# A change to a kernel

A Trainium2 kernel in raw Bass. Each change is traced through the code before it is run; then its result is given, and at the end why.

## The inputs

From the reference program:

~~~python
D_MODEL = 1024
BATCH = 1
SEQ = 512
DEPTH = 1
DEC_BATCH = 8
DEC_SEQ = 1
PAST_LEN = 4096
PAGE_SIZE = 128
D_A = D_MODEL
H_A = 8
DK_A = D_A // H_A
DV_A = D_A // H_A
D_B = D_MODEL
P_B = 64
H_B = D_B // P_B
N_STATE = 128
G_B = 2
CONV_W = 4
D_CONV_A = 2 * D_A
D_CONV_B = D_B + 2 * G_B * N_STATE
D_MIX = D_A + D_B
SPLIT_SIZES = (D_A, D_A, D_A, D_A, H_A, H_A, D_B, D_CONV_B, H_B)
D_PROJ = sum(SPLIT_SIZES)
CHUNK = 128
PEER_HEADS = 8
N_KEYS = 128
N_EXPERTS = N_KEYS * N_KEYS
D_KEY = 256
PEER_TOPK = 16
PEER_BLOCK = 256
EPS = 1e-6
kernel_name = 'hymba_mlstm_ssd_peer_step'
~~~

The reference program's inputs, by name, type and shape:

~~~text
x_prompt: float32 [1, 512, 1024]
x_sample: float32 [8, 1, 1024]
c_prompt: float32 [1, 1024]
c_sample: float32 [8, 1024]
state_mlstm_c: float32 [1, 8, 8, 128, 128]
state_mlstm_n: float32 [1, 8, 8, 128]
state_mlstm_m: float32 [1, 8, 8]
state_mlstm_conv: float32 [1, 8, 3, 2048]
state_ssm: float32 [1, 8, 16, 64, 128]
state_ssm_conv: float32 [1, 8, 3, 1536]
w_ada: float32 [1, 1024, 6144]
b_ada: float32 [1, 6144]
norm1_g: float32 [1, 1024]
norm2_g: float32 [1, 1024]
w_in: float32 [1, 1024, 6688]
mlstm_gate_b: float32 [1, 2, 8]
conv_a_w: float32 [1, 4, 2048]
conv_a_b: float32 [1, 2048]
mlstm_norm_g: float32 [1, 1024]
conv_b_w: float32 [1, 4, 1536]
conv_b_b: float32 [1, 1536]
dt_bias: float32 [1, 16]
a_log: float32 [1, 16]
d_skip: float32 [1, 16]
ssm_norm_g: float32 [1, 1024]
w_out: float32 [1, 2048, 1024]
peer_w_query: float32 [1, 1024, 2048]
peer_sub_keys: float32 [1, 2, 128, 128]
peer_u: float32 [1, 16384, 1024]
peer_v: float32 [1, 16384, 1024]
final_norm_g: float32 [1024]
~~~

## The kernel

This version passes the check below. Parts that the changes do not touch are left out, as marked.

~~~python
from contextlib import ExitStack
import concourse.bass as bass
from concourse import mybir
F32 = mybir.dt.float32
F32R = mybir.dt.float32r
BF16 = mybir.dt.bfloat16
U32 = mybir.dt.uint32
ALU = mybir.AluOpType
ACT = mybir.ActivationFunctionType
AX_X = mybir.AxisListType.X
P = 128
D = 1024
KD = D // P
T = 512
B = 8
N = T + B
HN = N // 2
L = 128
NC = T // L
H_A = 8
# ... lines 21 to 24 left out
NQ, NK, NV, NO, NZ, NX = 0, 8, 16, 24, 32, 40
# ... lines 26 to 39 left out
        self.engine, self.sem, self.n = engine, sem, 0
# ... lines 41 to 44 left out
class Phase(ExitStack):
# ... lines 46 to 49 left out
    def sem(self, name):
        self.semaphores.append(self.nc.alloc_semaphore(name=name))
        return self.semaphores[-1]
# ... lines 53 to 56 left out
class Area:
    def __init__(self, nc, ctx, name, size):
        self.nc, self.name, self.views = nc, name, 0
        self.offset = -(-nc.sbuf_base // 32) * 32
        ctx.enter_context(nc.sbuf_tensor(name, [P, size], F32))
def carve(area, at, shape, dt=F32):
# ... lines 63 to 72 left out
        self.nc, self.S, self.cols = nc, S, cols
# ... lines 74 to 85 left out
        at = slice(first, first + n)
        return self.nc.vector.tensor_tensor(self.S.mod[:, at, :], bank[:, 0:9 * n].rearrange("p (c s) -> p c s", s=9),
                                            bcast(self.S.vec[:, V_BADA + first:V_BADA + first + n], 2, 9), ALU.add)
class Setup:
    BLOCKS = 4
    AT_X, AT_ROWS, AT_MROWS = 16384, 20480, 21760
    def __init__(self, nc, A, S, ctx, banks, pairs, XH, XL, x_dram):
        sem = ctx.sem
        self.nc, self.A, self.S, self.XH, self.XL, self.x_dram = nc, A, S, XH, XL, x_dram
# ... lines 95 to 102 left out
        self.ps = [banks[2], banks[3], pairs[0][:, 0, :], banks[0], banks[1], pairs[0][:, 1, :], pairs[1][:, 0, :], pairs[1][:, 1, :]]
# ... lines 104 to 135 left out
    def load_inputs(self, sp):
        A = self.A
        for tile, at, src in self.loads:
# ... lines 139 to 141 left out
        wv = A["w_ada"][0].rearrange("(k p) n -> p k n", p=P)
# ... lines 143 to 145 left out
        A, S = self.A, self.S
# ... lines 147 to 150 left out
        for at, col, n in ((0, IG0, 8), (32, IG0 + 8, 8), (64, DT0, 16)):
            sp.dma_start(S.wg[:, :, at:at + n], wi[:, :, col:col + n]).then_inc(self.small_in, 16)
        for row, src in enumerate((A["mlstm_gate_b"][0, 0], A["mlstm_gate_b"][0, 1])):
# ... lines 154 to 158 left out
        nc, S = self.nc, self.S
        own = Chain(pool, self.pool_own)
# ... lines 161 to 166 left out
        own(nc.gpsimd.affine_select(out=S.far[:, :], in_=S.far[:, :], compare_op=ALU.is_ge, fill=FAR,
                                    base=0, pattern=[[1, P]], channel_multiplier=-1))
    def vector(self, dve, own):
        nc, S, ps, V = self.nc, self.S, self.ps, self.nc.vector
# ... lines 171 to 219 left out
        nc, S, A = self.nc, self.S, self.nc.scalar.activation
# ... lines 221 to 227 left out
        own = Chain(act, self.act_own)
# ... lines 229 to 237 left out
        S, A = self.S, self.nc.scalar.activation
# ... lines 239 to 245 left out
    def keep_gates(self, act, own):
        act.wait_ge(self.gated, 1)
        for h in range(2):
            last = self.nc.scalar.activation(self.S.gate[:, h * HN:(h + 1) * HN], self.gate[h][0:96, 0:HN], ACT.Copy)
        own(last)
    def tensor(self, pe):
        nc, S, ps = self.nc, self.S, self.ps
# ... lines 253 to 290 left out
class Gates:
    def __init__(self, nc, S, R, O, ctx, spare, tail, banks):
        sem = ctx.sem
        self.nc, self.S, self.R, self.O, self.at = nc, S, R, O, 0
# ... lines 295 to 298 left out
        R.a, R.M = row(H_A), row(H_A)
        R.cum, R.dt = row(H_B), row(H_B)
# ... lines 301 to 314 left out
        self.acted, self.zeroed, self.rowed, self.columned, self.expanded, self.spread, self.act_own, self.pool_own, self.out_done = (
            sem(n + "_gate") for n in ("acted", "zeroed", "rowed", "columned", "expanded", "spread", "act_own", "pool_own", "out_done"))
# ... lines 317 to 321 left out
        own = Chain(pool, self.pool_own)
        own(self.nc.gpsimd.memset(self.pick, 0.0))
        for at in (0, 32):
# ... lines 325 to 328 left out
        nc, S, R = self.nc, self.S, self.R
# ... lines 330 to 340 left out
    def scalar(self, act, own, part):
        nc, S, R = self.nc, self.S, self.R
# ... lines 343 to 355 left out
        elif part == 2:
            act.wait_ge(self.rowed, 2)
            for t in (self.row["inter"], self.row["w"], self.row["em"], self.rw, self.re, self.va, self.vb[:, 0:12]):
                last = A(t, t, ACT.Exp, scale=-1.0)
# ... lines 360 to 364 left out
    def vector(self, dve, own, part):
        S, R, v = self.S, self.R, self.nc.vector
# ... lines 367 to 391 left out
        elif part == 3:
            for c in range(NC):
                at = slice(c * L, (c + 1) * L)
                last = slice((c + 1) * L - 1, (c + 1) * L)
# ... lines 396 to 434 left out
class Ssd:
    HG = 4
    SUBS = H_B // HG
    def __init__(self, nc, S, R, O, ctx, at, banks, z_in):
        sem = ctx.sem
        self.nc, self.S, self.R, self.O, self.z_in = nc, S, R, O, z_in
# ... lines 441 to 451 left out
        self.X = [view((P, NC, L)) for _ in range(2)]
        self.E = [view((P, NC, L)) for _ in range(2)]
        self.so = view((P, 2, P))
        self.a, self.cb, self.py, self.px = banks
# ... lines 456 to 459 left out
        nc, S, m, HG = self.nc, self.S, self.m, self.HG
# ... lines 461 to 534 left out
        S, m, V, HG = self.S, self.m, self.nc.vector, self.HG
# ... lines 536 to 566 left out
    def exponents(self, dve, s, h):
        S, m = self.S, self.m
# ... lines 569 to 572 left out
        for c in range(NC):
            last = self.nc.vector.scalar_tensor_tensor(out=self.X[n % 2][:, c, :], in0=self.cb[:, c * L:(c + 1) * L], scalar=S.cols[:, c, 4, n:n + 1],
# ... lines 575 to 591 left out
        S, m, V, HG = self.S, self.m, self.nc.vector, self.HG
# ... lines 593 to 609 left out
def front_phase(nc, A, S, R, O, XH, XL, x_dram):
    per = 2
    cols = per * P
    wv = A["w_in"][0].rearrange("(k p) n -> p k n", p=P)
# ... lines 614 to 625 left out
    before = lambda n, act: sum(1 for i in range(n) if on_act[i] == act)
# ... lines 627 to 631 left out
    with Phase(nc) as ctx:
        sb = lambda n, s, d=F32: ctx.enter_context(nc.sbuf_tensor(f"{n}_in", s, d))
        wb = [sb(f"wb{i}", [P, KD, cols]) for i in range(2)]
        wH = [sb(f"wH{i}", [P, KD, P], F32R) for i in range(2)]
        wL = [sb(f"wL{i}", [P, KD, P], F32R) for i in range(2)]
        y = sb("y", [P, 2, T])
        ps = [ctx.enter_context(nc.psum_tensor(f"ps{i}_in", [P, 2, 512], F32)) for i in range(2)]
        banks = [ctx.enter_context(nc.psum_tensor(f"bank{i}_in", [P, 512], F32)) for i in range(4)]
        w_in = [ctx.sem(f"w_in{i}_in") for i in range(2)]
        high, low, product, by_act, by_dve, own_s, convd, used = (ctx.sem(f"{n}_in") for n in ("high", "low", "product", "by_act", "by_dve", "dve_own", "convd", "used"))
        X = Ssd(nc, S, R, O, ctx, 0, banks, by_act)
# ... lines 643 to 654 left out
        def _(sp):
            B0.load_inputs(sp)
            for p in range(len(chunks) // per):
# ... lines 658 to 660 left out
                sp.dma_start(wb[p % 2][:, :, :], wv[:, :, at:at + cols]).then_inc(w_in[p % 2], 16)
# ... lines 662 to 668 left out
            sp.wait_ge(X.m["o_done"], 16 * Ssd.SUBS)
            sp.wait_ge(G.out_done, 32)
        @block.scalar
        def _(act):
            own = Chain(act, G.act_own)
            def move_high(n):
                if n % per == 0:
                    act.wait_ge(w_in[n // per % 2], 16 * (n // (2 * per) + 1))
                if n >= 2:
                    act.wait_ge(product, n - 1)
                nc.scalar.activation(wH[n % 2][:, :, :], wb[n // per % 2][:, :, n % per * P:(n % per + 1) * P], ACT.Identity).then_inc(high, 1)
# ... lines 680 to 683 left out
            for n, (_, slot, kind, _) in enumerate(chunks):
# ... lines 685 to 694 left out
                elif on_act[n]:
                    act.wait_ge(product, n + 1)
                    nc.scalar.activation(split(slot), ps[n % 2][:, :, 0:HN], kind).then_inc(by_act, 1)
# ... lines 698 to 705 left out
                for k in z_done.get(n - 1, ()):
                    act.wait_ge(X.m["t_out"], k + 1)
# ... lines 708 to 719 left out
        def _(pool):
            B0.pool(pool)
            for n in range(len(chunks)):
                pool.wait_ge(high, n + 1)
                nc.gpsimd.tensor_tensor(wL[n % 2][:, :, :], wb[n // per % 2][:, :, n % per * P:(n % per + 1) * P], wH[n % 2][:, :, :].bitcast(F32),
                                        ALU.subtract).then_inc(low, 1)
# ... lines 726 to 777 left out
        def _(dve):
            V = nc.vector
            own = Chain(dve, own_s)
            def conv(n, slot, raw, taps, stride, bias):
# ... lines 782 to 791 left out
                for j in (2, 1, 0):
                    d = 3 - j
                    last = V.scalar_tensor_tensor(out=yc[:, d:T], in0=x[:, 0:T - d], scalar=tap(j), in1=yc[:, d:T], op0=ALU.mult, op1=ALU.add)
                    if j:
                        own(last)
                last.then_inc(convd, 1)
# ... lines 798 to 800 left out
            for n, (_, slot, kind, how) in enumerate(chunks):
                if 2 * n in hooks:
                    X.vector(dve, own, *hooks[2 * n])
                if 2 * n + 1 in hooks:
                    X.vector(dve, own, *hooks[2 * n + 1])
# ... lines 806 to 808 left out
                if not on_act[n]:
                    dve.wait_ge(product, n + 1)
                    V.tensor_copy(split(slot), ps[n % 2][:, :, 0:HN]).then_inc(by_dve, 1)
# ... lines 812 to 816 left out
def mlstm_phase(nc, A, S, R, O):
    with Phase(nc) as ctx:
        sem = ctx.sem
# ... lines 820 to 823 left out
        kw = [sb(f"kw{i}", [P, NC, P]) for i in range(2)]
        X = [sb(f"x_ml{i}", [P, NC, L]) for i in range(2)]
        E = [sb(f"e_ml{i}", [P, NC, L]) for i in range(2)]
        C = sb("c_ml", [P, H_A, V1])
        ti = [sb(f"ti_ml{i}", [P, V1]) for i in range(2)]
        sq = [sb(f"sq_ml{i}", [P, NC, P]) for i in range(2)]
        den, r, mean, var = (sb(f"{n}_ml", [P, NC, H_A]) for n in ("den", "r", "mean", "var"))
        bank = lambda n: ctx.enter_context(nc.psum_tensor(n, [P, 512], F32))
        qk, st = ([bank(f"{n}{i}_ml") for i in range(2)] for n in ("qk", "st"))
# ... lines 833 to 835 left out
        row_bank = pm[:, 9 * MODS:9 * MODS + P]
        wm = [carve(R.wstage, 1024 * i, (P, KD, P)) for i in range(AHEAD)]
        mrows = [sb(f"mrows{i}_ml", [P, P]) for i in range(2)]
        tail_bank = [trk, trv, st[0], st[1]]
        wm_in = [sem(f"wm_in{i}_ml") for i in range(AHEAD)]
# ... lines 841 to 847 stand in the diff
        scored, turned, kv_ready, exps, xs, weighed, stepped, scaled_i, c_ready, num_ready = (
            sem(n + "_ml") for n in ("scored", "turned", "kv_ready", "exps", "xs", "weighed", "stepped", "scaled_i", "c_ready", "num_ready"))
        ones_set, squared, centred, var_ready, scored_var, rooted, factor, normed, hturned, hmoved, dve_own, act_own, n_out, o_done = (
            sem(n + "_ml") for n in ("ones_set", "squared", "centred", "var_ready", "scored_var", "rooted", "factor", "normed", "hturned", "hmoved", "dve_own", "act_own", "n_out", "out_done"))
        block = ctx.enter_context(nc.Block())
        q, k, v = (lambda h, c, s=s: S.proj[:, s + h, c * L:(c + 1) * L] for s in (NQ, NK, NV))
# ... lines 854 to 858 left out
        def _(pe):
            def prepare(h, part):
                if part == 0 and h >= 2:
                    pe.wait_ge(weighed, h - 1)
                if part < 2:
                    for c in (2 * part, 2 * part + 1):
                        nc.tensor.matmul(qk[h % 2][:, c * L:(c + 1) * L], k(h, c), q(h, c), start=True, stop=True)
                    if part == 1:
                        if h:
                            pe.wait_ge(xs, h)
# ... lines 869 to 874 left out
                for c in range(NC):
                    src, to = (k, trk) if part == 2 else (v, trv)
                    mm = nc.tensor.transpose(to[:, c * L:(c + 1) * L], src(h, c), S.ident[:, :])
                if part == 3:
                    mm.then_inc(turned, 1)
            def step(h, c):
# ... lines 881 to 883 left out
                nc.tensor.matmul(st[n % 2][:, 0:V1], X[h % 2][:, c, :], va[h % 2][:, c, :], start=True, stop=True)
# ... lines 885 to 887 left out
                nc.tensor.matmul(st[n % 2][:, 260:260 + V1], kw[h % 2][:, c, :], va[h % 2][:, c, :], start=True, stop=True).then_inc(stepped, 1)
# ... lines 889 to 919 left out
            def tails(g):
                if g >= 4:
                    pe.wait_ge(rowed, g - 3)
# ... lines 923 to 938 left out
        def _(act):
            own = Chain(act, act_own)
            def keys_values(h):
# ... lines 942 to 944 left out
                nc.scalar.activation(va[h % 2][:, :, 0:P], trv[:, :].rearrange("p (c l) -> p c l", c=NC), ACT.Copy)
                for c in range(NC):
                    last = nc.scalar.activation(kw[h % 2][:, c, :], trk[:, c * L:(c + 1) * L], ACT.Copy, scale=col(c, 2, h))
                last.then_inc(kv_ready, 1)
            def exponentials(h):
                act.wait_ge(xs, h + 1)
                nc.scalar.activation(E[h % 2][:, :, :], X[h % 2][:, :, :], ACT.Exp, scale=-1.0).then_inc(exps, 1)
            def modulation(c):
# ... lines 953 to 955 left out
                nc.scalar.activation(mrows[c % 2][:, :], row_bank, ACT.Copy).then_inc(mrows_out, 1)
            def high(h):
                act.wait_ge(hmoved, h + 1)
                nc.scalar.activation(prompt(R.aH, h), S.proj[:, NQ + h, 0:T], ACT.Copy).then_inc(a_high, 1)
            def square(f):
                act.wait_ge(centred, f + 1)
                if f >= 2:
                    act.wait_ge(var_ready, f - 1)
                nc.scalar.activation(sq[f % 2][:, :, :], head(f), ACT.Square).then_inc(squared, 1)
            def root(g):
                act.wait_ge(scored_var, g + 1)
                own(nc.scalar.activation(pair(var, g), pair(var, g), ACT.Ln))
# ... lines 968 to 974 stand in the diff
            for h in range(H_A):
                if h + 1 < H_A:
                    keys_values(h + 1)
                g = h // 2 - 1
                for c in range(NC):
                    n = NC * h + c
                    if c:
# ... lines 982 to 984 left out
                        nc.scalar.activation(ti[n % 2][:, :], st[n % 2][:, 130:130 + V1], ACT.Copy, scale=col(c, 1, h)).then_inc(scaled_i, 1)
# ... lines 986 to 994 left out
                if h >= 6:
                    act.wait_ge(turned, H_A)
                    for k in range(4 * (h - 6), 4 * (h - 6) + 4):
                        nc.scalar.activation(prompt(R.zH, k), S.proj[:, NZ + k, 0:T], ACT.Copy).then_inc(z_high, 1)
            square(6)
            square(7)
            act.wait_ge(sampled, 1)
            nc.scalar.activation(S.proj[:, 0:16, T:N], ys[:, 0:16, :], ACT.Silu)
# ... lines 1003 to 1017 stand in the diff
            v = nc.gpsimd
            def scale(f):
                pool.wait_ge(factor, f // 2 + 1)
                v.tensor_tensor(head(f), head(f), bcast(var[:, :, f], 2, P), ALU.mult).then_inc(normed, 1)
            def low(h):
                pool.wait_ge(a_high, h + 1)
                v.tensor_tensor(prompt(R.aL, h), S.proj[:, NQ + h, 0:T], prompt(R.aH, h).bitcast(F32), ALU.subtract).then_inc(a_low, 1)
            for lo, n, w, b, buf in ((0, 16, V_CAW, V_CAB, S.cbufa), (16, 12, V_CBW, V_CBB, S.cbufb)):
                o, t = ys[:, lo:lo + n, :], yt[:, lo:lo + n, :]
                bv = buf[:, :].rearrange("p (b j r) -> p j r b", b=B, j=3)
                own(v.tensor_tensor(o, S.raw[:, lo:lo + n, 3:11], bcast(S.vec[:, w + 3 * n:w + 4 * n], 2, B), ALU.mult))
# ... lines 1029 to 1037 left out
            for k in range(4):
                pool.wait_ge(z_high, k + 1)
                v.tensor_tensor(prompt(R.zL, k), S.proj[:, NZ + k, 0:T], prompt(R.zH, k).bitcast(F32), ALU.subtract).then_inc(z_low, 1)
            scale(4)
            scale(5)
            for k in range(4, KD):
                pool.wait_ge(z_high, k + 1)
# ... lines 1045 to 1059 stand in the diff
            V = nc.vector
            for i in range(2):
                last = V.memset(va[i][:, :, P:V1], 1.0)
            last.then_inc(ones_set, 1)
            V.memset(row_bank, 0.0).then_inc(cleared, 1)
            def exponents(h):
# ... lines 1066 to 1068 left out
                for c in range(NC):
                    last = V.scalar_tensor_tensor(out=X[h % 2][:, c, :], in0=mb[:, c * L:(c + 1) * L], scalar=col(c, 0, h),
                                                  in1=S.far[:, :], op0=ALU.subtract, op1=ALU.max)
                last.then_inc(xs, 1)
            def weigh(h):
                dve.wait_ge(exps, h + 1)
                V.tensor_tensor(X[h % 2][:, :, :], E[h % 2][:, :, :], qk[h % 2][:, :].rearrange("p (c l) -> p c l", c=NC), ALU.mult).then_inc(weighed, 1)
            def denominators(g):
                dve.wait_ge(num_ready, NC * (2 * g + 2))
                last = num[:, :, 2 * g:2 * g + 2, P]
                own(V.scalar_tensor_tensor(out=pair(den, g), in0=last, scalar=-1.0, in1=last, op0=ALU.mult, op1=ALU.max))
                own(V.tensor_tensor(pair(den, g), pair(den, g), S.cols[:, :, 3, 2 * g:2 * g + 2], ALU.max))
                V.reciprocal(pair(r, g), pair(den, g))
            def centre(f):
                own(V.reduce_sum(mean[:, :, f], head(f), AX_X))
                own(V.tensor_scalar(mean[:, :, f], mean[:, :, f], 1.0 / P, None, ALU.mult))
                V.tensor_tensor(head(f), head(f), bcast(mean[:, :, f], 2, P), ALU.subtract).then_inc(centred, 1)
            def variance(f):
                dve.wait_ge(squared, f + 1)
                V.reduce_sum(var[:, :, f], sq[f % 2][:, :, :], AX_X).then_inc(var_ready, 1)
            def scaled_variance(g):
                dve.wait_ge(var_ready, 2 * g + 2)
# ... lines 1091 to 1096 left out
            def take(f, bank_):
                dve.wait_ge(hturned, f + 1)
                V.scalar_tensor_tensor(out=S.proj[:, NQ + f, 0:T], in0=bank_[:, :], scalar=S.vec[:, V_GA + f:V_GA + f + 1],
                                       in1=S.proj[:, NO + f, 0:T], op0=ALU.mult, op1=ALU.mult).then_inc(hmoved, 1)
            exponents(0)
            weigh(0)
            for h in range(H_A):
                g = h // 2 - 1
                for c in range(NC):
                    n = NC * h + c
                    dve.wait_ge(stepped, n + 1)
                    if c:
                        dve.wait_ge(scaled_i, 3 * h + c)
                        V.scalar_tensor_tensor(out=C[:, h, :], in0=C[:, h, :], scalar=S.ba[:, h, c:c + 1],
                                               in1=st[n % 2][:, 260:260 + V1], op0=ALU.mult, op1=ALU.add).then_inc(c_ready, 1)
                        V.tensor_tensor(num[:, c, h, :], ti[n % 2][:, :], st[n % 2][:, 0:V1], ALU.add).then_inc(num_ready, 1)
                    else:
                        V.tensor_copy(C[:, h, :], st[n % 2][:, 260:260 + V1]).then_inc(c_ready, 1)
                        V.tensor_copy(num[:, c, h, :], st[n % 2][:, 0:V1]).then_inc(num_ready, 1)
# ... lines 1116 to 1150 left out
        def _(sp):
            for key, old in (("conva", A["state_mlstm_conv"]), ("convb", A["state_ssm_conv"])):
                sp.dma_start(O["s_" + key][0, :, 0:2, :], old[0, :, 1:3, :]).then_inc(conv_out, 16)
# ... lines 1154 to 1157 left out
            for w, loaded in enumerate((w_first, w_second)):
                sp.wait_ge(m_product, MODS - 2 + 2 * w)
                sp.dma_start(R.raw[w], R.w_out_tile(w)).then_inc(loaded, 16)
            sp.wait_ge(c_ready, NC * H_A)
            sp.dma_start(O["p_c"][0, 0].rearrange("h d v -> d h v"), C[:, :, 0:P]).then_inc(o_done, 16)
            sp.wait_ge(n_out, 2)
# ... lines 1164 to 1172 stand in the diff
def out_phase(nc, A, S, R, O, x_dram):
    SQ, BUFS = 2, 4
# ... lines 1175 to 1186 stand in the diff
    T_YS = at_spread[2 * B - 1] + 1
    with Phase(nc) as ctx:
        sem = ctx.sem
# ... lines 1190 to 1195 stand in the diff
        vrow = sb("vrow", [SPLIT, D], F32R)
        brow = sb("brow", [SPLIT, 512], F32R)
        wk, qn, nd, hh, t1, t2 = (sb(f"{n}_sm", [P, B, H_A]) for n in ("wk", "qn", "nd", "hh", "t1", "t2"))
        dec, dt, yv, xd = (sb(f"{n}_sm", [P, KD, B]) for n in ("dec", "dt", "yv", "xd"))
        dsk = sb("dsk_sm", [P, KD])
# ... lines 1201 to 1205 left out
        po = [ctx.enter_context(nc.psum_tensor(f"po{i}_out", [P, 512], F32)) for i in range(2)]
        pv = [ctx.enter_context(nc.psum_tensor(f"pv{i}_sm", [P, 2, 512], F32)) for i in range(2)]
        pr = pv[1]
        ph = ctx.enter_context(nc.psum_tensor("ph_sm", [P, 512], F32))
        pm = ctx.enter_context(nc.psum_tensor("pm_sm", [P, 512], F32))
        m = {n: sem(n + "_sm") for n in ("zeroed", "highs", "gathered", "decayed", "in0", "in1", "in2", "in3", "turned", "rows", "spread", "updated", "read", "unit", "qn_in", "den_in", "num_in",
                                         "mean_in", "meant", "sq_in", "var_in", "var_out", "rooted", "n_in", "n_out", "o_done0", "o_done1", "o_done2", "o_done3", "o_done", "dve_own", "act_own")}
# ... lines 1213 to 1218 stand in the diff
        oc = O["s_c"][0].rearrange("b h d v -> d b h v")
        os_ = O["s_ssm"][0].rearrange("b (c a) p n -> (a p) b c n", a=2)
        wv = A["w_out"][0].rearrange("(k p) n -> p k n", p=P)
        x_sum, x_sq = S.proj[:, NX + 8, 0:T], [S.proj[:, NX + 9 + i, 0:T] for i in range(2)]
        at_evict = {8 * (n // 2) + 6 + 2 * (n % 2): n for n in range(KD)}
        units = [(a, b, SQ * u) for a, b in ((cv, oc), (sv, os_)) for u in range(NU)]
        sample_of = lambda k: S.proj[:, (NQ + k if k < KD else NZ + k - KD), T:N]
        @block.sync
        def _(sp):
# ... lines 1228 to 1237 stand in the diff
                if u >= BUFS:
                    sp.wait_ge(m[f"o_done{i}"], 16 * SQ)
                for b in range(SQ):
                    sp.dma_start(st[i][:, b], src[:, b0 + b]).then_inc(m[f"in{i}"], 16)
            for u in range(NU):
# ... lines 1243 to 1254 left out
            sp.dma_start(O["s_n"][0].rearrange("b h d -> (b h) d"), nrow[:, :]).then_inc(m["o_done"], 16)
            sp.wait_ge(m["o_done"], 16)
            for i in range(BUFS):
                sp.wait_ge(m[f"o_done{i}"], 2 * 16 * SQ)
        @block.gpsimd
        def _(pool):
            def move_low(v):
                pool.wait_ge(e["high"], v - 1)
                blocked = lambda t: t.rearrange("p (a b) n -> p a b n", a=2)
                nc.gpsimd.tensor_tensor(wL[v % 2], blocked(raw[v // 2 % 2][:, :, v % 2 * P:(v % 2 + 1) * P]), wH[v % 2].bitcast(F32), ALU.subtract).then_inc(e["low"], 1)
            def decay(u):
                pool.wait_ge(m[f"in{u % BUFS}"], 16 * SQ * (u // BUFS + 1))
                if u == 0:
                    pool.wait_ge(e["homes"], 2)
                if u == NU:
                    pool.wait_ge(m["gathered"], 1)
                for b in range(SQ):
                    s = SQ * (u % NU) + b
                    factor = ba[:, :, 4 + s] if u < NU else dec[:, :, s]
                    last = nc.gpsimd.tensor_tensor(st[u % BUFS][:, b], st[u % BUFS][:, b], bcast(factor, 2, P), ALU.mult)
                last.then_inc(m["decayed"], 1)
# ... lines 1276 to 1287 left out
        def _(pe):
# ... lines 1289 to 1312 left out
            def spread(s):
# ... lines 1314 to 1319 left out
                if s < B:
                    for j in range(2):
                        mm = nc.tensor.matmul(pv[s % 2][:, j, :], pick[:, b:b + 1].to_broadcast((SPLIT, P)), vrow[:, j * 512:(j + 1) * 512], start=True, stop=True)
                else:
                    mm = nc.tensor.matmul(pv[s % 2][:, 0, :], pick[:, b:b + 1].to_broadcast((SPLIT, P)), brow[:, :], start=True, stop=True)
                mm.then_inc(m["spread"], 1)
            def numerator(u, i):
                for i in (i, i + 1):
                    b, h = SQ * u + i // H_A, i % H_A
                    mm = nc.tensor.matmul(pm[:, b * H_A + h:b * H_A + h + 1], st[u][:, b % SQ, h, :], S.proj[:, NQ + h, T + b:T + b + 1],
                                          start=True, stop=True)
                if i == SQ * H_A - 1:
                    mm.then_inc(m["num_in"], 1)
            flat = lambda t: t.rearrange("p b h -> p (b h)")
            for t in range(HALVES):
                products(t)
                if t in SPREAD:
                    spread(SPREAD[t])
                if t == T_DEN:
                    pe.wait_ge(m["qn_in"], 1)
                    nc.tensor.matmul(pm[:, 64:128], S.ones[:, :], flat(qn[:, :, :]), start=True, stop=True).then_inc(m["den_in"], 1)
                    nc.tensor.transpose(ph[0:64, 0:P], S.n0[:, :], S.ident[:, :]).then_inc(m["n_in"], 1)
# ... lines 1342 to 1346 left out
                    nc.tensor.matmul(pm[:, 192:256], S.ones[:, :], flat(t1[:, :, :]), start=True, stop=True).then_inc(m["var_in"], 1)
                if t == T_YS + 2:
                    pe.wait_ge(e["z_sq"], 1)
                    for k in range(KD):
                        mm = nc.tensor.matmul(pm[:, 256:256 + B], S.ones[:, :], xd[:, k, :], start=(k == 0), stop=(k == KD - 1))
# ... lines 1352 to 1362 stand in the diff
                    nc.tensor.matmul(po[0][:, :], S.ones[:, :], x_sum, start=True, stop=True).then_inc(e["x_sum"], 1)
            pe.wait_ge(e["s_rows"], 1)
            for k in range(KD):
                mm = nc.tensor.transpose(ph[:, k * B:(k + 1) * B], rows[:, k * P:(k + 1) * P], S.ident[0:B, 0:B])
            mm.then_inc(e["s_turned"], 1)
        @block.scalar
        def _(act):
            own = Chain(act, m["act_own"])
            copy = lambda out, x: nc.scalar.activation(out, x, ACT.Copy)
            def move_high(v):
                if v >= 4:
                    act.wait_ge(w_in[v // 2 % 2], 16 * (v // 4))
                act.wait_ge(e["product"], v - 1)
                copy(wH[v % 2], raw[v // 2 % 2][:, :, v % 2 * P:(v % 2 + 1) * P].rearrange("p (a b) n -> p a b n", a=2)).then_inc(e["high"], 1)
            def store(u):
                if u < NU:
                    act.wait_ge(m["num_in"], u + 1)
                act.wait_ge(m["unit"], u + 1)
                for b in range(SQ):
                    act.dma_start(units[u][1][:, units[u][2] + b], st[u % BUFS][:, b]).then_inc(m[f"o_done{u % BUFS}"], 16)
# ... lines 1383 to 1409 left out
            act.wait_ge(e["s_product"], 8)
            copy(halves(rows), pv[0][0:B, :, :]).then_inc(e["s_rows"], 1)
        @block.vector
        def _(dve):
# ... lines 1414 to 1416 left out
            perm = lambda t: t.rearrange("p h b -> p b h")
# ... lines 1418 to 1421 left out
            V.tensor_copy(ba[:, :, :], S.ba)
            own(V.tensor_copy(bb[:, :, :], S.bb))
            dve.sem_inc(e["homes"], 1)
            dve.wait_ge(m["highs"], 1)
            V.tensor_tensor(vrow[32:32 + B, :].rearrange("p (a n) -> p a n", a=2), pr[0:B, :, :],
                            vrow[0:B, :].bitcast(F32).rearrange("p (a n) -> p a n", a=2), ALU.subtract)
# ... lines 1428 to 1449 stand in the diff
                dve.wait_ge(m["spread"], s + 1)
                for h in range(H_A):
                    last = V.scalar_tensor_tensor(out=st[u][:, b, h, :], in0=pv[s % 2][:, h // 4, h % 4 * P:h % 4 * P + P], scalar=wk[:, s, h:h + 1],
                                                  in1=st[u][:, b, h, :], op0=ALU.mult, op1=ALU.add)
                last.then_inc(m["read"], 1)
                if b == SQ - 1:
                    dve.wait_ge(m["read"], s + 1)
                    dve.sem_inc(m["unit"], 1)
            def ssd(s):
                u, b = divmod(s, SQ)
                dve.wait_ge(m["decayed"], NU + u + 1)
                dve.wait_ge(m["spread"], B + s + 1)
                for c in range(KD):
                    g = c // 4
                    last = V.scalar_tensor_tensor(out=st[u][:, b, c, :], in0=pv[s % 2][:, 0, g * P:(g + 1) * P], scalar=xd[:, c, s:s + 1],
                                                  in1=st[u][:, b, c, :], op0=ALU.mult, op1=ALU.add)
                own(last)
                for c in range(KD):
                    g = c // 4
                    last = V.tensor_tensor_reduce(out=junk[:, c, :], in0=pv[s % 2][:, 0, 256 + g * P:256 + (g + 1) * P], in1=st[u][:, b, c, :],
                                                  scale=1.0, scalar=0.0, op0=ALU.mult, op1=ALU.add, accum_out=yv[:, c, s:s + 1])
                own(last)
                dve.sem_inc(m["read"], 1)
                if b == SQ - 1:
# ... lines 1474 to 1478 left out
                V.scalar_tensor_tensor(out=S.xT[:, n, 0:T], in0=po[n % 2][:, :], scalar=S.mod[:, 16 + n, 0:1],
                                       in1=S.xT[:, n, 0:T], op0=ALU.mult, op1=ALU.add).then_inc(e["evicted"], 1)
            for t in range(HALVES + 1):
                v = t // 2 - 1
                if t >= 2 and t % 2 == 0 and v // 2 % 2:
                    evict(2 * (v // 4) + v % 2)
# ... lines 1485 to 1490 stand in the diff
                    own(V.tensor_copy(flat(nd[:, :, :]), pm[:, 64:128]))
                    own(V.scalar_tensor_tensor(out=nd[:, :, :], in0=nd[:, :, :], scalar=-1.0, in1=nd[:, :, :], op0=ALU.mult, op1=ALU.max))
                    own(V.tensor_tensor(nd[:, :, :], nd[:, :, :], perm(ba[:, :, 20:28]), ALU.max))
                    own(V.reciprocal(nd[:, :, :], nd[:, :, :]))
                    V.tensor_tensor(flat(hh[:, :, :]), pm[:, 0:64], flat(nd[:, :, :]), ALU.mult).then_inc(m["mean_in"], 1)
# ... lines 1496 to 1504 left out
                if t == T_HEADS + 1:
# ... lines 1506 to 1508 left out
                    V.tensor_tensor(qT, hh[:, :, :], perm(S.proj[:, NO:NO + 8, T:N]), ALU.mult)
                if t == T_YS:
                    own(V.tensor_tensor(xd[:, :, :], xs, bcast(dsk[:, :], 2, B), ALU.mult))
                    own(V.tensor_tensor(yv[:, :, :], yv[:, :, :], xd[:, :, :], ALU.add))
                    own(V.tensor_tensor(zs, yv[:, :, :], zs, ALU.mult))
                    V.tensor_tensor(xd[:, :, :], zs, zs, ALU.mult).then_inc(e["z_sq"], 1)
# ... lines 1515 to 1525 left out
            own(V.tensor_tensor(xd[:, :, :], ph[:, 0:KD * B].rearrange("p (k b) -> p k b", b=B), S.mod[:, 16:16 + KD, 1:9], ALU.mult))
            V.tensor_tensor(S.xT[:, :, T:N], S.xT[:, :, T:N], xd[:, :, :], ALU.add)
NB = [TOPK // (a + 1) for a in range(TOPK)]
NCAND = sum(NB)
LOW = -3.0e38
TB = 32
NTB = T // TB
JG = 4
NG = NKEY // JG
UNITS = NKEY
def query_phase(nc, A, S, XH, XL, hT, qry, PH_, PL_, buffers, sample_rows):
# ... lines 1537 to 1539 left out
    wv = A["peer_w_query"][0].rearrange("(k p) n -> p k n", p=P)
    BY_POOL = (1, 3, 5, 6, 7)
    with Phase(nc) as ctx:
        sb = lambda n, s: ctx.enter_context(nc.sbuf_tensor(f"{n}_query", s, F32))
        sem = ctx.sem
        wb = [carve(buffers, 2048 * i, (P, KD, cols)) for i in range(2)]
        wH = [carve(buffers, 4096 + 1024 * i, (P, KD, P), F32R) for i in range(2)]
        wL = [carve(buffers, 6144 + 1024 * i, (P, KD, P), F32R) for i in range(2)]
        rows = sb("rows", [B, D])
        rs = sb("rs", [P, B])
        sq = sb("sq", [P, KD, B])
        ps = [ctx.enter_context(nc.psum_tensor(f"ps{i}_query", [P, 2, 512], F32)) for i in range(2)]
        pt = ctx.enter_context(nc.psum_tensor("pt_query", [P, 2, 512], F32))
        pm = ctx.enter_context(nc.psum_tensor("pm_query", [P, 512], F32))
        w_in = [sem(f"w_in{i}_query") for i in range(2)]
        q = {n: sem(n + "_query") for n in ("high", "low", "product", "evicted", "shuffled", "scaled_dve", "scaled_pool", "gains", "x_high", "shifted", "x_low", "s_sq", "s_sum", "s_scaled",
# ... lines 1556 to 1560 left out
        def _(sp):
            for p in range(CHUNKS // per):
                if p >= 2:
                    sp.wait_ge(q["low"], per * (p - 1))
                sp.dma_start(wb[p % 2], wv[:, :, p * cols:(p + 1) * cols]).then_inc(w_in[p % 2], 16)
                if p == 3:
# ... lines 1567 to 1569 left out
                    for dst, src in ((PH_, XH), (PL_, XL)):
                        for a in range(4):
                            for g in range(4):
                                sp.dma_start(dst[32 * a:32 * a + 32, g::4, :].bitcast(F32),
                                             src[32 * g:32 * g + 32, 2 * a:2 * a + 2, 0:T].bitcast(F32)).then_inc(q["shuffled"], 16)
# ... lines 1575 to 1577 left out
        def _(pool):
            def move_low(n):
                pool.wait_ge(q["high"], n + 1)
                nc.gpsimd.tensor_tensor(wL[n % 2], wb[n // per % 2][:, :, n % per * P:(n % per + 1) * P], wH[n % 2].bitcast(F32), ALU.subtract).then_inc(q["low"], 1)
# ... lines 1582 to 1588 left out
        def _(act):
            own = Chain(act, q["act_own"])
            A_ = nc.scalar.activation
            def move_high(n):
                if n % per == 0:
                    act.wait_ge(w_in[n // per % 2], 16 * (n // (2 * per) + 1))
                if n >= 2:
                    act.wait_ge(q["product"], n - 1)
                A_(wH[n % 2], wb[n // per % 2][:, :, n % per * P:(n % per + 1) * P], ACT.Copy).then_inc(q["high"], 1)
# ... lines 1598 to 1612 left out
            A_(XH[:, :, T:N], sample, ACT.Copy).then_inc(q["s_high"], 1)
            for n in range(2, CHUNKS):
                move_high(n)
                if n == 3:
                    act.wait_ge(q["s_turned"], 1)
                    A_(halves(rows[:, :]), pt[0:B, :, :], ACT.Copy).then_inc(q["s_row"], 1)
# ... lines 1619 to 1643 left out
        def _(dve):
            own = Chain(dve, q["dve_own"])
            V = nc.vector
            V.tensor_tensor(sq[:, :, :], x_s, x_s, ALU.mult).then_inc(q["s_sq"], 1)
# ... lines 1648 to 1661 left out
            for k in range(KD):
# ... lines 1663 to 1665 left out
                V.tensor_tensor(XL[:, k, 0:T], hT[:, k, 0:T], XH[:, k, 0:T].bitcast(F32), ALU.subtract).then_inc(q["x_low"], 1)
# ... lines 1667 to 1677 left out
class TopK:
    def __init__(self, nc, S, work, at, rows, H):
        self.nc, self.S, self.H, self.rows, self.end = nc, S, H, rows, at
        self.hit = self.part(work, H * TOPK, NCAND)
        self.wk = self.hit.rearrange("p a b -> p (a b)")[:, 0:2 * H * NKEY].rearrange("p (l k) -> p l k", k=NKEY)
# ... lines 1683 to 1698 left out
    def best_of(self, own, half, values, work, top, idx, lists):
        V = self.nc.vector
        at = slice(8 * half, 8 * half + 8)
        src = work if half else values
        for l in lists:
            last = V.max(top[:, l, at], src[:, l, :])
        own(last)
        for l in lists:
            last = V.max_index(idx[:, l, at], top[:, l, at], src[:, l, :])
            if not half:
                last = V.match_replace(work[:, l, :], top[:, l, at], src[:, l, :], LOW)
# ... lines 1710 to 1714 left out
        V, n, H = self.nc.vector, self.rows, self.H
# ... lines 1716 to 1736 left out
        at = self.half_of(part)
# ... lines 1738 to 1744 left out
        V = self.nc.vector
# ... lines 1746 to 1748 left out
        V = self.nc.vector
# ... lines 1750 to 1752 left out
    def numbers(self, own, part=None):
        at = self.half_of(part)
        own(self.nc.vector.reduce_sum(self.ei[:, at], self.hit[:, at, :], AX_X))
    def experts(self, own, row, column):
        V = self.nc.vector
# ... lines 1758 to 1765 left out
        self.nc, self.S, self.dram, self.pa = nc, S, hidden_dram, pa
# ... lines 1767 to 1827 left out
def expert_phase(nc, A, S, O, qry, gates, hidden_dram, sample_rows):
# ... lines 1829 to 1835 left out
    with Phase(nc) as ctx:
        sem = ctx.sem
        banks = ctx.enter_context(nc.psum_tensor("bank", [P, 8, 512], F32))
        bank = [banks[:, i, :] for i in range(8)]
        quad = [b.rearrange("p (a n) -> p a n", n=P) for b in bank]
        H = Hidden(nc, A, S, ctx, bank[6:8], hidden_dram)
# ... lines 1842 to 1844 left out
        at = KS.end
# ... lines 1846 to 1852 left out
        us, xs = rows[0:2], rows[2:4]
# ... lines 1854 to 1860 left out
        sq = [carve(work, 13312 + 512 * i, (P, T)) for i in range(2)]
# ... lines 1862 to 1869 left out
        wH = [carve(sc, 4096, (P, JG, T), F32R), H.utH[:, :, :, :].rearrange("p a k n -> p (a k n)").rearrange("p (a b) -> p a b", b=T)]
        wL = [carve(sc, 6144, (P, JG, T), F32R), H.utL[:, :, :, :].rearrange("p a k n -> p (a k n)").rearrange("p (a b) -> p a b", b=T)]
        keys_in, keys_t, keys_s, gathered, scored, kept = (sem(n + "_sc") for n in ("keys_in", "keys_t", "keys_s", "gathered", "scored", "kept"))
# ... lines 1873 to 1876 left out
        v_high, v_low, weighted, w_high, w_low, mixed = (sem(n + "_v") for n in ("high", "low", "weighted", "w_high", "w_low", "mixed"))
# ... lines 1878 to 2350 left out
    S, R = Buffers(), Buffers()
# ... lines 2352 to 2355 left out
        S.ident = sb(whole, "ident", [P, P])
        S.ones = sb(whole, "ones", [P, P])
        S.iota = sb(whole, "iota", [P, P])
        S.vec = sb(whole, "vec", [P, NVEC])
        S.mod = sb(whole, "mod", [P, 48, 9])
        S.rb = sb(whole, "rb", [P, N])
        S.gs = sb(whole, "gs", [P, KD, 9])
        S.xarea = Area(nc, whole, "xarea", KD * N)
        S.xT = carve(S.xarea, 0, (P, KD, N))
# ... lines 2365 to 2373 left out
            S.raw = sb(mixers, "raw", [P, 28, 3 + B])
            S.n0 = sb(mixers, "n0", [P, 64])
# ... lines 2376 to 2404 left out
        S.accs = sb(whole, "accs", [P, KD, B])
# ... lines 2406 to 2448 left out
~~~

## The check

Each version is built for the chip and then run in the instruction-level simulator with its race detector on. The run must end, and the outputs must be finite and agree with the reference within bounds. A version can fail by a data race, a semaphore race, a deadlock, NaN or inf, wrong values, a read of memory that it has not written, or a refusal by the build. The simulator fills memory that was never written with NaN and refuses most reads of bytes that still belong to an earlier tile. The race detector takes semaphore waits and drains, with what follows from them, as order. Queue order serves between TensorE's matmuls and transposes, except in the row-tile case below; on another engine it does not order a compute instruction's write after an earlier compute instruction's read, whatever the distance. It also counts as data races, when nothing orders them, two engines on one PSUM bank and 32-partition quadrant, reads included; two matmuls from different row tiles of one tiling mode into one bank and quadrant; and two Pool instructions in which different Q7 cores both read or both write the same 16 partitions, the cores being counted from each operand's start partition. A wait on an engine's compute instruction covers its earlier compute instructions. Most reads of SBUF or PSUM bytes last written under another tensor's name are refused, padding included.

## Change 1, to the kernel above

~~~diff
--- before.py
+++ after.py
@@ -841,7 +841,7 @@
         cleared, m_product, mrows_out, mturned = (sem(n + "_ml") for n in ("cleared", "m_product", "mrows_out", "mturned"))
         wa = A["w_ada"][0].rearrange("(k p) n -> p k n", p=P)
         ys, yt = sb("ys_conv", [P, 28, B]), sb("yt_conv", [P, 28, B])
-        tail = lambda g, n: S.proj[0:11, NX + g:NX + g + n, 0:512]
+        tail = [t[0:11].rearrange("p c n -> p (c n)") for t in (X[0], X[1], E[0], E[1], kw[0], kw[1], sq[0])]
         conv_own, sampled, z_high, a_high, z_low, a_low, tailed, rowed, conv_out, w_first, w_second, w_high = (
             sem(n + "_ml") for n in ("conv_own", "sampled", "z_high", "a_high", "z_low", "a_low", "tailed", "rowed", "conv_out", "w_first", "w_second", "w_high"))
         prompt = lambda t, k: t[:, k, 0:T]
@@ -968,7 +968,9 @@
                 nc.scalar.activation(pair(var, g), pair(var, g), ACT.Exp, scale=-0.5).then_inc(rooted, 1)
             def tail_row(g):
                 act.wait_ge(tailed, g + 1)
-                nc.scalar.activation(tail(g, 1)[:, 0, :], tail_bank[g % 4][0:11, :], ACT.Copy).then_inc(rowed, 1)
+                if g == 6:
+                    act.wait_ge(var_ready, H_A)
+                nc.scalar.activation(tail[g], tail_bank[g % 4][0:11, :], ACT.Copy).then_inc(rowed, 1)
             act.wait_ge(ones_set, 1)
             keys_values(0)
             exponentials(0)
@@ -1003,15 +1005,14 @@
             nc.scalar.activation(S.proj[:, NX:NX + 12, T:N], ys[:, 16:28, :], ACT.Silu).then_inc(sampled, 1)
             high(4)
             high(5)
+            act.wait_ge(w_first, 16)
+            for v in range(2):
+                nc.scalar.activation(R.wH[v], R.raw[0][:, :, v * P:(v + 1) * P].rearrange("p (a b) n -> p a b n", a=2), ACT.Copy).then_inc(w_high, 1)
             root(3)
             for g in range(7):
                 tail_row(g)
             high(6)
             high(7)
-            act.wait_ge(conv_out, 16 * 6)
-            act.wait_ge(w_first, 16)
-            for v in range(2):
-                nc.scalar.activation(R.wH[v], R.raw[0][:, :, v * P:(v + 1) * P].rearrange("p (a b) n -> p a b n", a=2), ACT.Copy).then_inc(w_high, 1)
         @block.gpsimd
         def _(pool):
             own = Chain(pool, conv_own)
@@ -1045,15 +1046,15 @@
                 v.tensor_tensor(prompt(R.zL, k), S.proj[:, NZ + k, 0:T], prompt(R.zH, k).bitcast(F32), ALU.subtract).then_inc(z_low, 1)
             low(2)
             low(3)
+            for u in range(2):
+                pool.wait_ge(w_high, u + 1)
+                v.tensor_tensor(R.wL[u], R.raw[0][:, :, u * P:(u + 1) * P].rearrange("p (a b) n -> p a b n", a=2), R.wH[u].bitcast(F32), ALU.subtract)
             scale(6)
             scale(7)
             pool.wait_ge(sampled, 2)
             v.tensor_scalar(S.proj[:, NK:NK + 8, T:N], S.proj[:, NK:NK + 8, T:N], KSCALE, None, ALU.mult)
             for h in range(4, H_A):
                 low(h)
-            for u in range(2):
-                pool.wait_ge(w_high, u + 1)
-                v.tensor_tensor(R.wL[u], R.raw[0][:, :, u * P:(u + 1) * P].rearrange("p (a b) n -> p a b n", a=2), R.wH[u].bitcast(F32), ALU.subtract)
         @block.vector
         def _(dve):
             own = Chain(dve, dve_own)
@@ -1164,9 +1165,10 @@
             sp.dma_start(O["p_n"][0, 0], S.nrow).then_inc(o_done, 16)
             sp.wait_ge(rowed, 7)
             for key, n, at in (("conva", 4, 0), ("convb", 3, 4)):
-                sp.dma_start(O["p_" + key][0, 0].rearrange("j (g n) -> j g n", n=512), tail(at, n)[0:3]).then_inc(conv_out, 16)
-                sp.dma_start(O["s_" + key][0, :, 2, :].rearrange("b (g n) -> b g n", n=512), tail(at, n)[3:11]).then_inc(conv_out, 16)
-            sp.wait_ge(conv_out, 16 * 6)
+                for g in range(n):
+                    sp.dma_start(O["p_" + key][0, 0, :, g * 512:(g + 1) * 512], tail[at + g][0:3]).then_inc(conv_out, 16)
+                    sp.dma_start(O["s_" + key][0, :, 2, g * 512:(g + 1) * 512], tail[at + g][3:11]).then_inc(conv_out, 16)
+            sp.wait_ge(conv_out, 16 * 16)
             sp.wait_ge(o_done, 32)
             sp.wait_ge(w_first, 16)
             sp.wait_ge(w_second, 16)
@@ -1175,12 +1177,12 @@
     NU = B // SQ
     HALVES, UNITS_OUT = 32, 16
     SPREAD = {1 + s: s for s in range(B)}
-    SPREAD.update({10 + 7 * j // 5: B + j for j in range(B)})
+    SPREAD.update({12 + 7 * j // 5: B + j for j in range(B)})
     at_spread = {s: t for t, s in SPREAD.items()}
     NUMERATOR = {4 + 2 * u: u for u in range(NU)}
     STORE = {5 + 2 * u: u for u in range(NU)}
     STORE.update({at_spread[B + SQ * u + SQ - 1] + 1: NU + u for u in range(NU)})
-    DECAY = {max(at_spread[SQ * u] - 4, -1 - (u == 0)): u for u in range(2 * NU)}
+    DECAY = {max(at_spread[SQ * u] - (4 if u < NU else 2), -1 - (u == 0)): u for u in range(2 * NU)}
     LOAD_STATE = {7 + 2 * u: NU + u for u in range(NU)}
     LOAD_W = {4 * w - 7: w for w in range(3, 10)}
     T_DEN, T_MEAN, T_VAR, T_HEADS = 11, 14, 17, 19
@@ -1190,6 +1192,8 @@
         sb = lambda n, s, d=F32: ctx.enter_context(nc.sbuf_tensor(n, s, d))
         raw, wH, wL = R.raw, R.wH, R.wL
         wide = [carve(R.wstage, 2048 * i, (P, 2, D)) for i in range(2)]
+        tile_of = lambda w: st[w - 10][:, :, :, :].rearrange("p b h n -> p b (h n)") if 10 <= w < 14 else wide[w % 2]
+        lane = lambda w: (w - 8) % 4
         ba, bb = sb("ba_out", [P, H_A, 28]), sb("bb_out", [P, H_B, 21])
         pick = sb("pick_out", [SPLIT, H_B], F32R)
         st = [sb(f"state{i}", [P, SQ, 8, P]) for i in range(BUFS)]
@@ -1213,6 +1217,7 @@
         e = {n: sem(n + "_out") for n in ("high", "low", "product", "evicted", "homes", "x_in", "z_sq", "z_sum", "z_scaled", "z_rooted", "samples", "s_product", "s_rows", "s_turned",
                                           "squared", "added", "x_sum", "x_scaled")}
         w_in = [sem(f"w_in{i}_out") for i in range(2)]
+        wide_in = [sem(f"wide_in{i}_out") for i in range(4)]
         block = ctx.enter_context(nc.Block())
         cv = A["state_mlstm_c"][0].rearrange("b h d v -> d b h v")
         sv = A["state_ssm"][0].rearrange("b (c a) p n -> (a p) b c n", a=2)
@@ -1228,10 +1233,14 @@
             def load_w(w):
                 if 3 <= w < 10:
                     sp.wait_ge(e["low"], 2 * (w - 2))
-                if w >= 10:
-                    sp.wait_ge(e["s_product"], w - 9)
-                tile, src = (raw[w % 2], R.w_out_tile(w)) if w < 8 else (wide[w % 2], wv[:, 2 * (w - 8):2 * (w - 7), :])
-                sp.dma_start(tile, src).then_inc(w_in[w % 2], 16)
+                if 10 <= w < 14:
+                    sp.wait_ge(m[f"o_done{w - 10}"], 2 * 16 * SQ)
+                if w >= 14:
+                    sp.wait_ge(e["s_product"], w - 13)
+                if w < 8:
+                    sp.dma_start(raw[w % 2], R.w_out_tile(w)).then_inc(w_in[w % 2], 16)
+                else:
+                    sp.dma_start(tile_of(w), wv[:, 2 * (w - 8):2 * (w - 7), :]).then_inc(wide_in[lane(w)], 16)
             def load_state(u):
                 src, _, b0 = units[u]
                 i = u % BUFS
@@ -1352,11 +1361,11 @@
                     mm.then_inc(e["z_sum"], 1)
             pe.wait_ge(e["samples"], 1)
             for w in range(8, 16):
-                pe.wait_ge(w_in[w % 2], 16 * (w // 2))
+                pe.wait_ge(wide_in[lane(w)], 16 * ((w - 8) // 4 + 1))
                 for i in range(2):
                     k = 2 * (w - 8) + i
                     for c in range(2):
-                        mm = nc.tensor.matmul(pv[0][0:B, c, :], sample_of(k), wide[w % 2][:, i, c * 512:(c + 1) * 512], start=(k == 0), stop=(k == 2 * KD - 1))
+                        mm = nc.tensor.matmul(pv[0][0:B, c, :], sample_of(k), tile_of(w)[:, i, c * 512:(c + 1) * 512], start=(k == 0), stop=(k == 2 * KD - 1))
                 mm.then_inc(e["s_product"], 1)
                 if w == 10:
                     pe.wait_ge(e["added"], KD - 1)
@@ -1428,22 +1437,24 @@
             V.tensor_tensor(brow[32:32 + B, :], ph[0:B, :], brow[0:B, :].bitcast(F32), ALU.subtract).then_inc(m["rows"], 1)
             kT, qT = (perm(S.proj[:, s:s + 8, T:N]) for s in (NK, NQ))
             own(V.tensor_tensor(wk[:, :, :], kT, perm(ba[:, :, 12:20]), ALU.mult))
-            n0 = S.n0[:, :].rearrange("p (b h) -> p b h", b=B)
-            own(V.tensor_tensor(n0, n0, perm(ba[:, :, 4:12]), ALU.mult))
-            own(V.tensor_tensor(n0, n0, wk[:, :, :], ALU.add))
-            V.tensor_tensor(qn[:, :, :], n0, qT, ALU.mult).then_inc(m["qn_in"], 1)
-            for a in range(2):
-                ps = slice(64 * a, 64 * a + 64)
-                V.tensor_copy(dec[ps], bb[ps, a::2, 4:12])
-                V.tensor_copy(dt[ps], bb[ps, a::2, 12:20])
-                last = V.tensor_copy(dsk[ps], bb[ps, a::2, 20])
-            last.then_inc(m["gathered"], 1)
             xs = S.proj[:, NX:NX + KD, T:N]
             zs = S.proj[:, NZ:NZ + KD, T:N]
             dve.wait_ge(m["rows"], 1)
-            dve.wait_ge(m["gathered"], 1)
-            own(V.memset(yv[:, :, :], 0.0))
-            own(V.tensor_tensor(xd[:, :, :], dt[:, :, :], xs, ALU.mult))
+            def gather():
+                for a in range(2):
+                    ps = slice(64 * a, 64 * a + 64)
+                    V.tensor_copy(dec[ps], bb[ps, a::2, 4:12])
+                    V.tensor_copy(dt[ps], bb[ps, a::2, 12:20])
+                    last = V.tensor_copy(dsk[ps], bb[ps, a::2, 20])
+                last.then_inc(m["gathered"], 1)
+            def norms():
+                n0 = S.n0[:, :].rearrange("p (b h) -> p b h", b=B)
+                own(V.tensor_tensor(n0, n0, perm(ba[:, :, 4:12]), ALU.mult))
+                own(V.tensor_tensor(n0, n0, wk[:, :, :], ALU.add))
+                V.tensor_tensor(qn[:, :, :], n0, qT, ALU.mult).then_inc(m["qn_in"], 1)
+                dve.wait_ge(m["gathered"], 1)
+                own(V.memset(yv[:, :, :], 0.0))
+                own(V.tensor_tensor(xd[:, :, :], dt[:, :, :], xs, ALU.mult))
             def heads(s):
                 u, b = divmod(s, SQ)
                 dve.wait_ge(m["decayed"], u + 1)
@@ -1485,6 +1496,10 @@
                 if t in SPREAD:
                     s = SPREAD[t]
                     (heads if s < B else ssd)(s % B)
+                if t == 3:
+                    gather()
+                if t == 8:
+                    norms()
                 if t == T_DEN + 1:
                     dve.wait_ge(m["den_in"], 1)
                     dve.wait_ge(m["num_in"], NU)
~~~

### Trace

**Step 1. The hunks in order.**
- mlstm `tail`: from `S.proj[0:11, NX+g…]` to seven `[11, 512]` views of `X[0..1]`, `E[0..1]`, `kw[0..1]`, `sq[0]`.
- `tail_row`: writes `tail[g]`; a new wait `var_ready >= H_A` at g = 6.
- ACT: the `R.wH` copies move ahead of `root(3)`; the wait `conv_out >= 96` goes.
- Pool: the `R.wL` subtractions move ahead of `scale(6)`.
- SP: 14 tail DMAs replace 4; the final wait becomes `16 * 16`.
- out_phase: `SPREAD` second half starts at 12; `DECAY` lead is 2 for the second half.
- `tile_of`, `lane`, four `wide_in` semaphores; `load_w` and PE's sample loop use them; w = 10..13 land in `st[0..3]`.
- DVE: `gather()` moves to t = 3, `norms()` to t = 8.

**Step 2. Tail views: shapes and writers.** `X`, `E`, `kw`, `sq` are each `[P, NC, 128]` with NC = 4, so `"p c n -> p (c n)"` gives 512 columns and `tail_bank[g % 4][0:11, :]` has 512. ACT writes from PSUM to SBUF in F32, which is legal, and the DMA reads the same named tensor.

Can ACT write `X[0]` or `X[1]` while PE still reads it? ACT's step loop reads `st[n % 2][:, 130:…]` up to n = 31. The wait guarding that read is left out (982 to 984), but it needs the step's matmuls. `root(3)` also precedes the tail rows on ACT, and its `scored_var` follows DVE work on `num` of all heads, which waits on `stepped`. The `.then_inc(stepped, 1)` sits on the `kw` matmul, the step's last, so X and kw reads are covered. E is read by `weigh`, whose result is the X that PE consumes, so the same chain covers E. `sq[0]` is read by `variance(6)`, and `var_ready >= 8` covers it.

**Step 3. Tail DMAs.** Two conv state copies plus 2 × (4 + 3) = 14 make 16, so the wait at 256 is the exact total. Before, 2 + 4 = 6 matched 96. Each source is `[3, 512]` or `[8, 512]` against `[3, 512]` and `[8, 512]` in DRAM. SP waits for the total, so the buffers are finished with before the phase ends.

**Step 4. The moved `R.wH` and `R.wL`.** Their placement is left out. The removed `conv_out` wait fits a store over the old tail slots, and the tails no longer sit there.

Can ACT's earlier `w_first` wait deadlock? SP loads `raw[0]` after `m_product >= MODS - 2`, which PE increments; the PE lines are left out. The printed ACT code shows no modulation call after the head loop, so nothing visible makes `m_product` depend on `root(3)`. Pool's `w_high` wait comes after `scale(5)`, which is what `high(5)` needs on ACT. The printed lines show no cycle.

**Step 5. Schedule numbers in out_phase.** Second-half `SPREAD` keys are 12, 13, 14, 16, 17, 19, 20, 21, so T_YS = 22. `STORE` adds 14, 17, 20, 22. `DECAY` becomes -2, -1, 1, 3, 10, 12, 15, 18, all distinct.

Unit 4: `store(0)` at 5, `load_state(4)` at 7, `decay(4)` at 10, `ssd(0)` at 12. Last unit: store 11, load 13, decay 18, ssd 20. Each stage comes after what it needs. The z sum on PE falls at t = 24, inside 32.

**Step 6. `gather` and `norms`.** Does anything read `dec`, `dt`, `dsk`, `xd`, `yv` or `qn` too early? `decay(4)` waits `gathered`, issued at DVE t = 3. `norms` waits `gathered` before reading `dt`. `xd` and `yv` are set at t = 8, and the first `ssd` is at t = 12. PE's `qn_in` wait is at t = 11. `wk` is still made before `heads(0)` and passed through `own`. The reads of `ba` and `bb` follow their `own` copies. All of these are in order.

**Step 7. Sample weights in `st`.** `st[w-10]` is `[P, 2, 8, 128]`, viewed as `[P, 2, 1024]`, which matches `wv[:, 2*(w-8):2*(w-7), :]`. The wait `o_done{i} >= 64` is two units of two DMAs at 16 each, so both stores of that slot have finished and, through `unit` and `num_in`, DVE and PE reads too. Tiles 14 and 15 reuse `wide[0]` and `wide[1]` after `s_product` 1 and 2, which are w = 8 and 9. The data buffers are safe on the SP side.

**Step 8. The semaphores of those loads.** Lanes: w = 8 to 0, 9 to 1, 10 to 2, 11 to 3, 12 to 0, 13 to 1, 14 to 2, 15 to 3. PE waits `wide_in[lane(w)], 16 * ((w - 8) // 4 + 1)`: 16 for w = 8..11 and 32 for w = 12..15.

Is the w = 8 load known to have landed before w = 12 is issued on the same semaphore? SP's printed guard for w = 12 is only `sp.wait_ge(m["o_done2"], 64)`, the state store of unit 6 (ACT's t = 20). Loads 9, 10 and 11 wait `low >= 14`, `o_done0` and `o_done1`. None of these follows from `wide_in[0]` or from PE's use of w = 8. `s_product`, which would prove it, is consulted only for w >= 14.

So w = 8 and w = 12 can be in flight together, and PE's wait for `wide_in[0] >= 16` can be met by w = 12's increments, or by a mix. The Trainium skill's DMA page, on why a DMA counts by 16, says two DMAs in flight sharing one semaphore let such a wait pass before the first has fully landed. It also says completion is not FIFO per issuing engine, so SP's issue order does not help.

**Step 9. The other lanes.** w = 13 against w = 9 on lane 1 has the same gap through `o_done3`. For w = 14, `s_product >= 1` proves only w = 8 consumed, not w = 10, which shares lane 2. For w = 15, `s_product >= 2` does not prove w = 11 on lane 3. The old code gated w = 10 on w = 8's product, so one load at a time stood on each `w_in`.

Could an unseen SP line close it? Lines 1243 to 1254 are left out, and they hold the calls. A wait there would have to follow from `wide_in`, which only PE is seen to read; PE then signals `s_product`, whose printed SP waits are those in `load_w`. Nothing printed closes it.

**Step 10. Remaining items.** `w_in` now serves only w < 8, and `move_high`'s counts `16 * (v // 4)` reach only those loads. `tile_of` names `st` before its definition, but the lambda is called later. The SBUF change is nil.

**Step 11. Weighing.** The mlstm moves and the DVE reordering look ordered. The fault is that six free tiles share four semaphores: two loads on one lane have no order between the first one's wait and the second one's increments. That is a semaphore race on order alone, whatever the timing, with the unordered PE read of `wide[0]` as its consequence. The forecast is that the detector reports the semaphore race first.

Verdict before the run: it fails with a semaphore race (chance of passing: 13 in 100).

### Result

The version failed with a semaphore race.

~~~text
SemaphoreRace: PE (I-7092) waits for semaphore $152 wide_in0_out >= 16, which can be met by SP (I-6450) (incremented it to 16) and also by SP (I-6458) (incremented it to 32): on hardware the wait may pass after either.
~~~

## Trying a fix

Step 8 found it: PE's wait `wide_in0_out >= 16` is for w = 8, and SP's increments to 16 and 32 are the loads of w = 8 and w = 12. Step 9's lanes 1 to 3 need mending too; six separate lanes keep the early loads.

~~~diff
--- before.py
+++ after.py
@@ -1194,5 +1194,5 @@
         wide = [carve(R.wstage, 2048 * i, (P, 2, D)) for i in range(2)]
         tile_of = lambda w: st[w - 10][:, :, :, :].rearrange("p b h n -> p b (h n)") if 10 <= w < 14 else wide[w % 2]
-        lane = lambda w: (w - 8) % 4
+        lane = lambda w: (w - 8) % 6
         ba, bb = sb("ba_out", [P, H_A, 28]), sb("bb_out", [P, H_B, 21])
         pick = sb("pick_out", [SPLIT, H_B], F32R)
@@ -1218,5 +1218,5 @@
                                           "squared", "added", "x_sum", "x_scaled")}
         w_in = [sem(f"w_in{i}_out") for i in range(2)]
-        wide_in = [sem(f"wide_in{i}_out") for i in range(4)]
+        wide_in = [sem(f"wide_in{i}_out") for i in range(6)]
         block = ctx.enter_context(nc.Block())
         cv = A["state_mlstm_c"][0].rearrange("b h d v -> d b h v")
@@ -1362,5 +1362,5 @@
             pe.wait_ge(e["samples"], 1)
             for w in range(8, 16):
-                pe.wait_ge(wide_in[lane(w)], 16 * ((w - 8) // 4 + 1))
+                pe.wait_ge(wide_in[lane(w)], 16 * ((w - 8) // 6 + 1))
                 for i in range(2):
                     k = 2 * (w - 8) + i
~~~

Loads 8 to 13 each get their own semaphore. Loads 14 and 15 return to lanes 0 and 1 with a count of 32, after `s_product` 1 and 2, which follow PE's waits for loads 8 and 9. Two more semaphores are needed; the message's number 152 leaves room below 256. The remaining risk is a fault elsewhere that this one hid, such as an order resting on left-out lines. Chance of passing: 85 in 100.

The patched version passed the check.

The run confirms that the race on the shared lanes is gone and that no second fault hid behind it in the simulator; the patched version was not run on a chip. The patch cures the fault and adds no wait. It costs two semaphores and gives up no overlap. Another place is `load_w`: with four lanes, `s_product` >= w - 11 from w = 12 on would do, but would hold those prefetches back.

## Why change 1 failed

The message shows a wait that the increments of two loads can meet. Such a wait is a race, unless the increments it does not count are ordered after the wait or after those it counts. In the kernel before the change, `sp.wait_ge(e["s_product"], w - 9)` held each later wide load until PE had consumed the previous one on its `w_in`. On a chip PE could read `wide[0]` before w = 8 has fully landed, if both loads are in flight; not run.

The trace in hindsight. Step 8 decided it, and the message names the semaphore and the wait that it singled out. The result does not report step 9's lanes 1 to 3; in the patched version lanes 2 and 3 carry one load each, and the second loads of lanes 0 and 1 are issued after `s_product` 1 and 2. Steps 2, 4, 8 and 9 rested partly on left-out lines. The patched version keeps the tail moves, the `R.wH` move and the `gather`/`norms` split, so the simulator accepts them; that settles nothing about the chip.

To carry over. When a change deepens DMA prefetch over shared semaphores, check for each load that an earlier load's wait on the same semaphore does not count that its issue is ordered after that wait, or after the completion increments that the wait counts; a guard that frees the destination buffer does not by itself give that order.
